# A change to a kernel

A Trainium2 kernel in Tile for eight cores. Each change is traced through the code before it is run; then its result is given, and at the end why.

## The inputs

From the reference program:

~~~python
D_MODEL = 2048
BATCH = 1
SEQ = 256
DEPTH = 1
GLA_HEADS = 4
GLA_DK = D_MODEL // 2 // GLA_HEADS
GLA_DV = D_MODEL // GLA_HEADS
GLA_QK_W = GLA_HEADS * GLA_DK
GLA_V_W = GLA_HEADS * GLA_DV
GLA_LOWRANK = 16
GLA_GATE_NORM = 16.0
GLA_CHUNK = 64
DIL_PATTERNS = ((128, 1), (512, 4), (2048, 16))
DIL_SLOTS = 8
DIL_HEAD_DIM = 128
DIL_W = DIL_SLOTS * DIL_HEAD_DIM
DIL_STEPS = 128
DIL_BLOCK = 128
N_DIL_HEADS = len(DIL_PATTERNS) * DIL_SLOTS
REL_BUCKETS = 32
REL_MAX_DIST = 2048
D_FF = -(-8 * D_MODEL // (3 * 256)) * 256
RMS_EPS = 1e-6
NEG_INF = -1e30
D_IN = 2 * GLA_QK_W + 2 * GLA_V_W + GLA_LOWRANK + 3 * len(DIL_PATTERNS) * DIL_W + 2 * D_MODEL
kernel_name = "hybrid_gla_dilated_gated_merge"
_first_inputs = setup_float32
_narrow_inputs = setup_float32
~~~

The reference program's inputs, by name, type and shape, before any split over the cores:

~~~text
x: bfloat16 [1, 256, 2048]
attn_norm: bfloat16 [1, 2048]
w_in: bfloat16 [1, 2048, 19472]
w_gk_up: bfloat16 [1, 16, 1024]
b_gk: bfloat16 [1, 1024]
gla_norm: bfloat16 [1, 512]
b_gate: bfloat16 [1, 4096]
w_branch_gla: bfloat16 [1, 2048, 2048]
w_branch_dil: bfloat16 [1, 1024, 2048]
w_out: bfloat16 [1, 2048, 2048]
ffn_norm: bfloat16 [1, 2048]
w_ffn_in: bfloat16 [1, 2048, 11264]
w_ffn_out: bfloat16 [1, 5632, 2048]
rel_bias: bfloat16 [32, 24]
final_norm: bfloat16 [2048]
~~~

## The kernel

This version passes the check below.

~~~python
import math
import ml_dtypes
import numpy as np
import concourse.bass as bass
from concourse import mybir
from concourse.replica_groups import get_cc_xor_peer_info
BF = mybir.dt.bfloat16
F32 = mybir.dt.float32
U8 = mybir.dt.uint8
ACTF = mybir.ActivationFunctionType
ALU = mybir.AluOpType
AX = mybir.AxisListType
PE = mybir.EngineType.PE
ENG = {PE, mybir.EngineType.DVE, mybir.EngineType.Activation, mybir.EngineType.Pool}
ALL = ("core_a", "core_b", "hbm")
HEAD = ("core_a", "core_b")
D = 2048
NK = D // 128
FF = 5632
FC = FF // 8
EPS = 1e-6
NEG = -1e30
OFF_K, OFF_V, OFF_G, OFF_LR, OFF_DIL = 1024, 2048, 4096, 6144, 6160
OFF_GA = OFF_DIL + 9 * 1024
OFF_GB = OFF_GA + 2048
DILS = (1, 4, 16)
def input_shard_spec():
    return {
        "w_gk_up": (None, None, HEAD),
        "b_gk": (None, HEAD),
        "gla_norm": (None, "hbm"),
        "w_branch_gla": (None, None, ALL),
        "w_branch_dil": (None, None, ALL),
        "w_out": (None, None, ALL),
        "ffn_norm": (None, ALL),
        "w_ffn_out": (None, None, ALL),
        "final_norm": (ALL,),
    }
def _bucket(dist):
    max_exact = 16
    d = np.maximum(dist, 1).astype(np.float64)
    large = max_exact + (np.log(d / max_exact) / math.log(2048 / max_exact) * 16).astype(np.int64)
    large = np.minimum(large, 31)
    return np.where(dist < max_exact, dist, large).astype(np.int32)
NB = [min(128 * d, 256) // d + 1 for d in DILS]
NB0 = [sum(NB[:g]) for g in range(4)]
def _onehot():
    t = np.zeros((32, NB0[3]), np.float32)
    for g, dil in enumerate(DILS):
        dist = np.arange(NB[g])[::-1] * dil
        t[_bucket(dist), NB0[g] + np.arange(NB[g])] = 1.0
    return t.astype(ml_dtypes.bfloat16)
def kernel(tc, ins, outs):
    nc = tc.nc
    out = outs[0]
    V, S, G, T, SY = nc.vector, nc.scalar, nc.gpsimd, nc.tensor, nc.sync
    pid = nc.partition_id()
    hd = pid // 2
    w_in = ins["w_in"][0].rearrange("(k p) c -> p k c", p=128)
    w_fi = ins["w_ffn_in"][0].rearrange("(k p) (t c) -> p k t c", p=128, t=2)
    x_in = ins["x"][0].rearrange("(t p) c -> p t c", p=128)
    c_onehot = nc.inline_tensor(_onehot(), name="c_onehot")
    jj, ii = np.meshgrid(np.arange(128), np.arange(128), indexing="ij")
    am = ((jj <= ii) & (jj // 64 == ii // 64)).astype(np.uint8)
    c_am = nc.inline_tensor(np.concatenate([am, am], 1), name="c_am")
    qsc = np.ones((8, 128), np.float32)
    qsc[[0, 3, 6]] = 128.0**-0.5
    c_qs = nc.inline_tensor(qsc, name="c_qs")
    bt_dram = nc.dram_tensor("bt_dram", [1, 1536], BF)
    from contextlib import ExitStack
    sync_dep = mybir.DependencyInfo(mybir.DependencyClass.Sync, mybir.DependencyReason.SCHED_ONLY)
    wq = []
    def wload(out_ap, in_ap, depth=3):
        ins_ = SY.dma_start(out=out_ap, in_=in_ap)
        wq.append(ins_.ins)
        while hold:
            tc.add_manual_dep(ins_.ins, hold.pop().name, sync_dep, reason="held until the exchange is out")
        if depth and len(wq) > depth:
            tc.add_manual_dep(ins_.ins, wq[-1 - depth].name, sync_dep, reason="bounded prefetch")
    hold = []
    def gate_after(i):
        hold.append(i.ins)
    def split(pool, col, name):
        n = col.shape[-1]
        hl = pool.tile([128, 2, n], BF, name=name)
        V.tensor_copy(hl[:, 0, :], col[:])
        V.tensor_tensor(hl[:, 1, :], col[:], hl[:, 0, :], ALU.subtract)
        return hl
    def spread(ps_ap, hl, t):
        for v in range(2):
            T.matmul(ps_ap, lhsT=hl[:, v, t : t + 1].to_broadcast([128, 128]), rhs=idb[:], start=v == 0, stop=v == 1)
    fl = lambda ap: ap.rearrange("p a b -> p (a b)")
    GRP = [list(range(8))]
    HS = [slice(0, 128), slice(128, 256)]
    es = ExitStack()
    with es:
        P = es.enter_context(tc.sbuf_pool(name="persist", bufs=1))
        WR = es.enter_context(tc.sbuf_pool(name="wreg", bufs=1))
        PS = es.enter_context(tc.psum_pool(name="ps", bufs=1))
        def psum(shape, dt=F32, tag="mm", name=None):
            return PS.tile(shape, dt, name=name or tag, tag=tag, bufs={"mm": 3, "att": 3, "sc": 1}[tag])
        wQ = WR.tile([128, NK, 256], BF, name="wQ", offset=0)
        wD = WR.tile([128, NK, 1152], BF, name="wD", offset=8192)
        xr = WR.tile([128, 2, D], BF, name="xr", offset=47104)
        wV = WR.tile([128, NK, 256], BF, name="wV", offset=55296)
        wGo = WR.tile([128, NK, 256], BF, name="wGo", offset=63488)
        wF = WR.tile([128, NK, 2 * FC + 64], BF, name="wF", offset=0)
        wX = WR.tile([128, 8, 6, 256], BF, name="wX", offset=47104)
        wG = P.tile([128, NK, 512], BF, name="wG")
        wBd = P.tile([128, 8, 256], BF, name="wBd")
        wBg = P.tile([128, NK, 256], BF, name="wBg")
        wO = P.tile([128, NK, 256], BF, name="wO")
        idb = P.tile([128, 128], BF, name="idb")
        vecT = P.tile([128, 32], F32, name="vecT")
        halfb = P.tile([128, 4], F32, name="halfb")
        hgla = P.tile([128, 2], F32, name="hgla")
        hffn = P.tile([128, 2], F32, name="hffn")
        mhalf = P.tile([128, 2], F32, name="mhalf")
        ones_bf = P.tile([128, 1], BF, name="ones_bf")
        gfin = P.tile([128, 256], BF, name="gfin")
        xT = P.tile([128, 2, 256], F32, name="xT")
        xTg = P.tile([128, 2, 256], F32, name="xTg")
        tgate = P.tile([128, 4, 256], BF, name="tgate")
        t1 = P.tile([128, 2, 256], F32, name="t1")
        x1b = P.tile([128, 2, 256], BF, name="x1b")
        stats_all = P.tile([128, 8, 2], F32, name="stats_all")
        lr_all = P.tile([128, 256], BF, name="lr_all")
        qk2 = P.tile([128, 2, 2, 256], BF, name="qk2")
        m_buf = [P.tile([128, 8, 2, 128], BF, name=f"m_buf{h}") for h in range(2)]
        rx = P.tile([128, 8, 256], BF, name="rx")
        od_all = P.tile([128, 8, 256], BF, name="od_all")
        og_all = [P.tile([128, 8, 2, 128], BF, name=f"og_all{h}") for h in range(2)]
        sq_all = [P.tile([128, 9], F32, name=f"sq_all{h}") for h in range(2)]
        m_all = [t[:] for t in m_buf]
        x1_all = og_all
        cc1 = tc.collective(
            replica_groups=GRP,
            sems=17,
            shared_outs=[stats_all[:], lr_all[:], qk2[:], rx[:], od_all[:]] + m_all + [t[:] for t in og_all] + [t[:, 0:8] for t in sq_all],
        )
        def sender(cc):
            sems = list(cc.sems)
            def send(dst, src, pat, how="repeat"):
                sm = sems.pop(0)
                cc.remote_dma_broadcast_einops(dst, src, remote_sem=sm, **{how: pat})
                cc.wait_inc(sm, 16, acquire=[dst])
            send.take = lambda: sems.pop(0)
            return send
        with tc.sbuf_pool(name="temps", bufs=1) as A, cc1 as cc, tc.manual_schedule(engines=ENG):
            send = sender(cc)
            hT = A.tile([128, NK, 256], BF, name="hT")
            f2k = lambda name, shape: A.tile(shape, F32, name=name, tag="f2k", bufs=5)
            warm = A.tile([128, 128], BF, name="warm")
            V.memset(warm[:], 0.5)
            wact = A.tile([128, 1], BF, name="wact")
            S.copy(wact[:], warm[:, 0:1])
            pw = psum([128, 128], tag="sc")
            def keep_warm(n):
                for _ in range(n):
                    T.matmul(pw[:], lhsT=warm[:], rhs=warm[:], start=True, stop=True)
            def x_load(q, ts=slice(0, 2)):
                SY.dma_start(out=xr[:, ts, q * 512 : q * 512 + 512], in_=x_in[:, ts, q * 512 : q * 512 + 512])
            def col_load(dst, base, n, step, depth=3):
                for k0 in range(0, NK, step):
                    ks = slice(k0, k0 + step)
                    wload(dst[:, ks, :], w_in[:, ks, bass.ds(base, n)], depth)
            G.memset(idb[:], 0.0)
            G.affine_select(out=idb[:], in_=idb[:], compare_op=ALU.not_equal, fill=1.0, base=0, pattern=[[-1, 128]], channel_multiplier=1)
            vecA = A.tile([16, 128], BF, name="vecA")
            S.dma_start(out=vecA[:], in_=ins["attn_norm"][0].rearrange("(r c) -> r c", c=128))
            def q_load(k0, n):
                ks = slice(k0, k0 + n)
                wload(wQ[:, ks, :], w_in[:, ks, bass.ds((pid % 2) * 1024 + hd * 256, 256)], 0)
            for q in range(3):
                x_load(q)
            q_load(0, 2)
            q_load(2, 2)
            q_load(4, 4)
            x_load(3, slice(0, 1))
            x_load(3, slice(1, 2))
            q_load(8, 4)
            q_load(12, 4)
            wlr = A.tile([128, 2, 16], BF, name="wlr")
            SY.dma_start(out=wlr[:], in_=w_in[:, bass.ds(pid * 2, 2), OFF_LR : OFF_LR + 16])
            wgk = A.tile([128, 256], BF, name="wgk")
            for c0 in range(0, 1024, 256):
                col_load(wD[:, :, c0 : c0 + 256], pid * 1024 + OFF_DIL + c0, 256, 8 if c0 else 4, 3 if c0 else 5)
                if c0 == 0:
                    SY.dma_start(out=wgk[:], in_=ins["w_gk_up"][0].unsqueeze(0).to_broadcast([8, 16, 256]))
            col_load(wD[:, :, 1024:1152], pid * 128 + OFF_DIL + 8 * 1024, 128, 8)
            col_load(wV, pid * 256 + OFF_V, 256, 8)
            col_load(wGo, pid * 256 + OFF_G, 256, 8)
            for j, base in enumerate((OFF_GA, OFF_GB)):
                col_load(wG[:, :, j * 256 : j * 256 + 256], pid * 256 + base, 256, 8)
            qs = A.tile([128, 1], F32, name="qs")
            G.dma_start(out=qs[:], in_=c_qs[bass.ds(pid, 1), :].rearrange("a p -> p a"))
            rbt = A.tile([32, 3], BF, name="rbt")
            rbv = ins["rel_bias"].rearrange("b (g s) -> b g s", s=8)
            G.dma_start(out=rbt[:].unsqueeze(2), in_=rbv[:, :, bass.ds(pid, 1)])
            onehot = A.tile([32, NB0[3]], BF, name="onehot")
            G.dma_start(out=onehot[:], in_=c_onehot[:, :])
            vecs = A.tile([10, 128], BF, name="vecs")
            G.dma_start(out=vecs[8:10, :], in_=ins["b_gk"][0].rearrange("(r c) -> r c", c=128))
            G.dma_start(out=vecs[0:2, :], in_=ins["gla_norm"][0].rearrange("(r c) -> r c", c=128))
            G.dma_start(out=vecs[2:4, :], in_=ins["ffn_norm"][0].rearrange("(r c) -> r c", c=128))
            bgv = ins["b_gate"][0].rearrange("(t r c) -> t r c", t=2, c=128)
            G.dma_start(out=vecs[4:6, :], in_=bgv[0, bass.ds(pid * 2, 2), :])
            G.dma_start(out=vecs[6:8, :], in_=bgv[1, bass.ds(pid * 2, 2), :])
            G.memset(mhalf[:], -0.5)
            G.memset(ones_bf[:], 1.0)
            for t_ in sq_all:
                G.memset(t_[:, 8:9], EPS)
            scm = f2k("scm", [128, 8, 64])
            G.memset(scm[:], 1.0)
            G.memset(scm[:, :, 0:1], 0.0)
            keep_warm(29)
            pv = psum([128, 16], BF, tag="mm")
            T.transpose(pv[:], vecA[:], idb[0:16, 0:16])
            V.tensor_copy(vecT[:, 0:16], pv[:])
            def x_transpose(q4, mid=None):
                kts = (q4 * 4, q4 * 4 + 2)
                pts = [psum([128, 2, 256], BF, tag="att" if kt == 6 else "mm") for kt in kts]
                def pair(kt, pt, t):
                    for j in range(2):
                        T.transpose(pt[:, j, t * 128 : t * 128 + 128], xr[:, t, (kt + j) * 128 : (kt + j) * 128 + 128], idb[:])
                if q4 == 3:
                    for t in range(2):
                        for kt, pt in zip(kts, pts):
                            pair(kt, pt, t)
                for kt, pt in zip(kts, pts):
                    if q4 < 3:
                        for t in range(2):
                            pair(kt, pt, t)
                    if mid and kt % 4 == 0:
                        mid()
                    if kt % 4 == 0:
                        V.tensor_tensor(hT[:, kt : kt + 2, :], pt[:], vecT[:, kt : kt + 2].unsqueeze(2).to_broadcast([128, 2, 256]), ALU.mult)
                    else:
                        for j in range(2):
                            S.activation(hT[:, kt + j, :], pt[:, j, :], ACTF.Copy, scale=vecT[:, kt + j : kt + j + 1])
            def proj(ps_ap, wt, ks=range(NK)):
                first = None
                for kt in ks:
                    mi = T.matmul(ps_ap, lhsT=wt(kt), rhs=hT[:, kt, :], start=kt == 0, stop=kt == NK - 1)
                    first = first or mi
                return first
            def proj_tok(ps_ap, t, wt):
                for kt in range(NK):
                    T.matmul(ps_ap, lhsT=hT[:, kt, t * 128 : t * 128 + 128], rhs=wt(kt), start=kt == 0, stop=kt == NK - 1)
            pq = [psum([128, 256], tag="att") for _ in range(2)]
            def qk(ks):
                for d in range(2):
                    proj(pq[d][:], lambda kt: wQ[:, kt, d * 128 : d * 128 + 128], ks)
            x_transpose(0)
            x_transpose(1)
            x_transpose(2, lambda: qk(range(0, 2)))
            for k0 in (2, 4, 6):
                qk(range(k0, k0 + 2))
            x_transpose(3)
            qk(range(8, 12))
            hown = A.tile([128, 2, 256], BF, name="hown")
            V.tensor_copy(hown[:], hT[:, bass.ds(pid * 2, 2), :])
            ss = A.tile([128, 2], F32, name="ss")
            junk = A.tile([128, 8, 256], BF, name="junk", tag="u4")
            junk2 = A.tile([128, 8, 256], BF, name="junk2", tag="z4")
            S.activation(fl(junk[:]), xr[:, 0, :], ACTF.Square, scale=D**-0.5, accum_out=ss[:, 0:1])
            V.scalar_tensor_tensor(fl(junk2[:]), xr[:, 1, :], 1.0 / D, xr[:, 1, :], ALU.mult, ALU.mult, accum_out=ss[:, 1:2])
            rs = A.tile([128, 2], F32, name="rs")
            V.tensor_scalar(ss[:], ss[:], EPS, None, ALU.add)
            G.tensor_tensor(rs[:], ss[:], mhalf[:], ALU.pow)
            rs_hl = split(A, rs, "rs_hl")
            qk(range(12, 16))
            plr = psum([16, 256], tag="att")
            for j in range(2):
                T.matmul(plr[:], lhsT=wlr[:, j, :], rhs=hown[:, j, :], start=j == 0, stop=j == 1)
            lr = A.tile([16, 256], BF, name="lr")
            V.tensor_copy(lr[:], plr[:])
            send(lr_all[:], lr[:], "R p f -> S (R p) f")
            flip = A.tile([128, 128], BF, name="flip")
            G.memset(flip[:], 0.0)
            G.affine_select(out=flip[:], in_=flip[:], compare_op=ALU.not_equal, fill=1.0, base=-127, pattern=[[1, 128]], channel_multiplier=1)
            amask = A.tile([128, 2, 128], U8, name="amask")
            G.dma_start(out=fl(amask[:]), in_=c_am[:, :])
            us = A.tile([128, 8, 256], BF, name="us", tag="u4")
            def unit_out(i, pd):
                V.tensor_tensor(us[:, i, :], pd[:], rbxd[:], ALU.mult)
            def unit(i):
                pd = psum([128, 256])
                proj(pd[:], lambda kt: wD[:, kt, i * 128 : i * 128 + 128])
                unit_out(i, pd)
            pd2 = [psum([128, 256]) for _ in range(2)]
            for ks in (range(0, 4), range(4, 8), range(8, 12), range(12, 16)):
                for i in range(2):
                    proj(pd2[i][:], lambda kt: wD[:, kt, i * 128 : i * 128 + 128], ks)
            prx = psum([128, 2, 128], tag="sc")
            for t in range(2):
                spread(prx[:, t, :], rs_hl, t)
            rbx = A.tile([128, 1, 256], F32, name="rbx")
            V.tensor_copy(rbx[:, 0, :], fl(prx[:]))
            rbxd = A.tile([128, 256], F32, name="rbxd")
            V.tensor_scalar(rbxd[:], rbx[:, 0, :], qs[:, 0:1], None, ALU.mult)
            rbx2 = rbx[:].to_broadcast([128, 2, 256])
            qk_sb = A.tile([128, 2, 256], BF, name="qk_sb")
            for d in range(2):
                V.tensor_tensor(qk_sb[:, d, :], pq[d][:], rbx[:, 0, :], ALU.mult)
            V.tensor_copy(qk2[:, bass.ds(pid % 2, 1)].rearrange("p a b c -> p (a b) c"), qk_sb[:])
            qk_sem = send.take()
            for arm in tc.SwitchCoreId([mybir.EngineType.Pool], n=128):
                peer = get_cc_xor_peer_info(arm.logical, 1, node_id_4=arm.node_id_4)
                cc.remote_dma(
                    qk2[:, arm.logical % 2],
                    qk_sb[:],
                    remote_sem=qk_sem,
                    pid=peer.peer_pid,
                    routing_id=peer.peer_routing_id,
                    dma_engine_mask=peer.peer_dma_mask,
                )
            cc.wait_inc(qk_sem, 16, acquire=[qk2[:]])
            for i in range(2):
                unit_out(i, pd2[i])
            brow = A.tile([1, 3, 512], BF, name="brow")
            G.memset(brow[:], NEG)
            pr = psum([1, NB0[3]], tag="att")
            for g in range(3):
                T.matmul(pr[:, NB0[g] : NB0[g + 1]], lhsT=rbt[:, g : g + 1], rhs=onehot[:, NB0[g] : NB0[g + 1]], start=True, stop=True)
            for g, dil in enumerate(DILS):
                V.tensor_copy(brow[:, g, 256 - (NB[g] - 1) * dil : 257 : dil], pr[:, NB0[g] : NB0[g + 1]])
            G.dma_start(out=bt_dram[:, :], in_=fl(brow[:]))
            BT = A.tile([128, 3, 256], BF, name="BT")
            G.dma_start(out=BT[:], in_=bass.AP(bt_dram, 1, [[1, 128], [512, 3], [1, 256]]))
            unit(2)
            pv2 = psum([128, 10], BF, tag="sc")
            T.transpose(pv2[:], vecs[:], idb[0:10, 0:10])
            V.tensor_copy(vecT[:, 16:26], pv2[:])
            G.tensor_scalar(halfb[:], vecT[:, 20:24], 0.5, None, ALU.mult)
            G.tensor_scalar(hgla[:], vecT[:, 16:18], 0.5, None, ALU.mult)
            G.tensor_scalar(hffn[:], vecT[:, 18:20], 0.5, None, ALU.mult)
            pg = psum([128, 2, 256], tag="att")
            for d in range(2):
                T.matmul(pg[:, d, :], lhsT=wgk[:, d * 128 : d * 128 + 128], rhs=lr_all[:], start=True, stop=True)
            gl = f2k("gl", [128, 2, 256])
            V.tensor_tensor(gl[:], pg[:], rbx2, ALU.mult)
            t_abs = f2k("t_abs", [128, 512])
            for d in range(2):
                S.activation(t_abs[:, d * 256 : d * 256 + 256], gl[:, d, :], ACTF.Abs, bias=vecT[:, 24 + d : 25 + d])
            S.activation(t_abs[:], t_abs[:], ACTF.Exp, scale=-1.0)
            S.activation(t_abs[:], t_abs[:], ACTF.Ln, bias=1.0)
            for d in range(2):
                V.tensor_scalar(gl[:, d, :], gl[:, d, :], vecT[:, 24 + d : 25 + d], 0.0, ALU.add, ALU.min)
            unit(3)
            V.tensor_tensor(t_abs[:], fl(gl[:]), t_abs[:], ALU.subtract)
            bcum = f2k("bcum", [128, 512])
            V.tensor_tensor_scan(bcum[:], fl(scm[:]), t_abs[:], 0.0, ALU.mult, ALU.add)
            eb = f2k("eb", [128, 2, 256])
            S.activation(fl(eb[:]), bcum[:], ACTF.Exp, scale=1.0 / 16)
            enb = f2k("enb", [128, 2, 256])
            S.activation(fl(enb[:]), bcum[:], ACTF.Exp, scale=-1.0 / 16)
            unit(4)
            qe = A.tile([128, 2, 256], BF, name="qe")
            V.scalar_tensor_tensor(qe[:], qk2[:, 0:1].rearrange("p a b c -> p (a b) c"), 1.0 / 16, eb[:], ALU.mult, ALU.mult)
            unit(5)
            ke = A.tile([128, 2, 256], BF, name="ke")
            V.tensor_tensor(ke[:], qk2[:, 1:2].rearrange("p a b c -> p (a b) c"), enb[:], ALU.mult)
            kte = A.tile([128, 8, 64], BF, name="kte")
            ebc = eb[:].rearrange("p d (c i) -> p (d c) i", i=64)
            V.tensor_tensor(kte[:], ke[:].rearrange("p d (c i) -> p (d c) i", i=64), ebc[:, :, 63:64].to_broadcast([128, 8, 64]), ALU.mult)
            unit(6)
            unit(7)
            send(rx[:], us[:], "R p S f -> S p R f", "rearrange")
            vd = A.tile([128, 2, 3, 128], BF, name="vd")
            for t in range(2):
                pd8 = psum([128, 128])
                proj_tok(pd8[:], t, lambda kt: wD[:, kt, 1024:1152])
                S.activation(vd[:, t, 2, :], pd8[:], ACTF.Copy, scale=rs[:, t : t + 1])
            xo = A.tile([128, 2, 256], BF, name="xo")
            V.tensor_copy(xo[:], xr[:, :, bass.ds(pid * 256, 256)])
            for hk in range(2):
                ks = slice(hk * 8, hk * 8 + 8)
                wload(wBg[:, ks], ins["w_branch_gla"][0].rearrange("(k p) c -> p k c", p=128)[:, ks])
            wload(wBd[:], ins["w_branch_dil"][0].rearrange("(k p) c -> p k c", p=128))
            for hk in range(2):
                ks = slice(hk * 8, hk * 8 + 8)
                wload(wO[:, ks], ins["w_out"][0].rearrange("(k p) c -> p k c", p=128)[:, ks])
            def first_f(t_, k4):
                ks = slice(k4, k4 + 4)
                wload(wF[:, ks, t_ * 768 : t_ * 768 + 256], w_fi[:, ks, t_, bass.ds(pid * FC, 256)], 5)
            for k4 in (0, 4):
                first_f(0, k4)
                if k4 == 0:
                    first_f(1, k4)
            ktT = A.tile([128, 2, 256], BF, name="ktT")
            pkt = psum([128, 2, 256], BF, tag="att")
            ktef = kte[:].rearrange("p (d c) i -> p d (c i)", d=2)
            for t in range(2):
                for d in range(2):
                    T.transpose(pkt[:, t, d * 128 : d * 128 + 128], ktef[:, d, t * 128 : t * 128 + 128], idb[:])
            S.copy(fl(ktT[:]), fl(pkt[:]))
            att = A.tile([128, 2, 128], BF, name="att")
            G.memset(att[:], 0.0)
            pa = psum([128, 2, 128], tag="att")
            for t in range(2):
                for d in range(2):
                    T.matmul(pa[:, t, :], lhsT=ke[:, d, t * 128 : t * 128 + 128], rhs=qe[:, d, t * 128 : t * 128 + 128], start=d == 0, stop=d == 1)
            V.copy_predicated(att[:], amask[:], pa[:])
            v_sb = A.tile([128, 2, 256], BF, name="v_sb")
            for t in range(2):
                pvv = psum([128, 256])
                proj_tok(pvv[:], t, lambda kt: wV[:, kt, :])
                S.activation(v_sb[:, t, :], pvv[:], ACTF.Copy, scale=rs[:, t : t + 1])
            p_n = [None, None]
            def scores(qi, tag):
                nj = 128 * (qi + 1)
                psc = psum([128, 4, 256] if qi else [128, 3, 128], tag=tag)
                for g in range(3):
                    T.matmul(psc[:, g, 0:nj], lhsT=flip[:], rhs=BT[:, g, 256 - nj : 256], start=True, stop=False)
                    T.matmul(psc[:, g, 0:nj], lhsT=rx[:, 3 * g, qi * 128 : qi * 128 + 128], rhs=rx[:, 3 * g + 1, 0:nj], start=False, stop=True)
                return psc
            def softmax(qi, psc):
                nj = 128 * (qi + 1)
                mx = A.tile([128, 1], F32, name=f"mx{qi}")
                V.tensor_reduce(mx[:], psc[:, 0:3, 0:nj], AX.XY, ALU.max, negate=True)
                pe_ = A.tile([128, 3, nj], BF, name=f"p{qi}")
                ls = A.tile([128, 1], F32, name=f"ls{qi}")
                S.activation(pe_[:], psc[:, 0:3, 0:nj], ACTF.Exp, bias=mx[:], accum_out=ls[:])
                return pe_, ls
            def normalise(qi, pe_, ls):
                rl = A.tile([128, 1], F32, name=f"rl{qi}")
                V.reciprocal(rl[:], ls[:])
                V.tensor_scalar(fl(pe_[:]), fl(pe_[:]), rl[:], None, ALU.mult)
                p_n[qi] = pe_
            St = A.tile([128, 3, 2, 256], BF, name="St")
            def state_mm(c):
                t, r0 = c // 2, (c % 2) * 64
                pst = psum([128, 2, 256], tag="att")
                for d in range(2):
                    T.matmul(
                        pst[:, d, :],
                        lhsT=ktT[r0 : r0 + 64, t, d * 128 : d * 128 + 128],
                        rhs=v_sb[r0 : r0 + 64, t, :],
                        start=True,
                        stop=True,
                    )
                return pst
            def state_acc(c, pst):
                if c == 0:
                    V.tensor_copy(fl(St[:, 0]), fl(pst[:]))
                else:
                    for d in range(2):
                        V.scalar_tensor_tensor(St[:, c, d], St[:, c - 1, d], ebc[:, d * 4 + c, 63:64], pst[:, d], ALU.mult, ALU.add)
            psc1 = scores(1, "sc")
            psc0 = scores(0, "mm")
            pst = [state_mm(c) for c in range(3)]
            sm1 = softmax(1, psc1)
            state_acc(0, pst[0])
            sm0 = softmax(0, psc0)
            state_acc(1, pst[1])
            state_acc(2, pst[2])
            normalise(1, *sm1)
            normalise(0, *sm0)
            pgo = psum([128, 2, 256])
            proj(pgo[:, 0, :], lambda kt: wGo[:, kt, 0:128])
            pvt = psum([128, 2, 2, 128], BF, tag="att")
            for g in range(2):
                for t in range(2):
                    T.transpose(pvt[:, t, g, :], rx[:, 3 * g + 2, t * 128 : t * 128 + 128], idb[:])
            S.copy(vd[:, :, 0:2, :], pvt[:])
            po = [psum([128, 2, 128], tag="att") for _ in range(2)]
            sqo = A.tile([128, 2, 2, 128], BF, name="sqo")
            for t in range(2):
                for vt in range(2):
                    c0 = 2 * t
                    T.matmul(po[t][:, vt, :], lhsT=v_sb[:, t, vt * 128 : vt * 128 + 128], rhs=att[:, t, :], start=True, stop=False)
                    for c in (c0, c0 + 1):
                        if c == 0:
                            continue
                        for d in range(2):
                            T.matmul(
                                po[t][:, vt, (c % 2) * 64 : (c % 2) * 64 + 64],
                                lhsT=St[:, c - 1, d, vt * 128 : vt * 128 + 128],
                                rhs=qe[:, d, c * 64 : c * 64 + 64],
                                start=False,
                                stop=c == c0 + 1 and d == 1,
                            )
                S.activation(fl(sqo[:, t]), fl(po[t][:]), ACTF.Square, scale=512.0**-0.5)
            proj(pgo[:, 1, :], lambda kt: wGo[:, kt, 128:256])
            pss = psum([128, 2], tag="att")
            for t in range(2):
                for vt in range(2):
                    T.matmul(pss[:, t : t + 1], lhsT=sqo[:, t, vt, :], rhs=ones_bf[:], start=vt == 0, stop=vt == 1)
            st = A.tile([128, 2], F32, name="st")
            V.tensor_copy(st[:], pss[:])
            send(stats_all[:], st[:], "R p f -> S p R f")
            ppt = psum([128, 9, 128], BF, tag="sc")
            pT = A.tile([128, 9, 128], BF, name="pT")
            for g in range(3):
                for jt in range(2):
                    T.transpose(ppt[:, 3 + g * 2 + jt, :], p_n[1][:, g, jt * 128 : jt * 128 + 128], idb[:])
            for g in range(3):
                T.transpose(ppt[:, g, :], p_n[0][:, g, :], idb[:])
            V.tensor_copy(fl(pT[:]), fl(ppt[:]))
            ug = f2k("ug", [128, 2, 256])
            V.tensor_tensor(ug[:], pgo[:], rbx2, ALU.mult)
            tg = A.tile([128, 2, 256], BF, name="tg")
            S.activation(fl(tg[:]), fl(ug[:]), ACTF.Tanh, scale=0.5)
            def late_f(t_, k4):
                ks = slice(k4, k4 + 4)
                wload(wF[:, ks, t_ * 768 + 256 : t_ * 768 + 704], w_fi[:, ks, t_, bass.ds(pid * FC + 256, 448)])
            pga = [None, None]
            def gate_mm(j, ct):
                if ct == 0:
                    pga[j] = psum([128, 2, 256], name=f"pga{j}")
                return proj(pga[j][:, ct, :], lambda kt: wG[:, kt, j * 256 + ct * 128 : 128 + j * 256 + ct * 128])
            def gate_out(j):
                uga = f2k("uga", [128, 2, 256])
                V.tensor_tensor(uga[:], pga[j][:], rbx2, ALU.mult)
                for ct in range(2):
                    S.activation(tgate[:, 2 * j + ct, :], uga[:, ct, :], ACTF.Tanh, scale=0.5, bias=halfb[:, 2 * j + ct : 2 * j + ct + 1])
            gate_mm(1, 0)
            st2 = A.tile([128, 2, 1], F32, name="st2")
            hp = stats_all[:, bass.ds(hd * 2, 2), :].rearrange("p r t -> p t r")
            V.tensor_reduce(st2[:], hp, AX.X, ALU.add)
            rg = A.tile([128, 2], F32, name="rg")
            st3 = A.tile([128, 2], F32, name="st3")
            V.tensor_scalar(st3[:], st2[:, :, 0], EPS, None, ALU.add)
            G.tensor_tensor(rg[:], st3[:], mhalf[:], ALU.pow)
            sg = ug
            V.scalar_tensor_tensor(fl(sg[:]), fl(tg[:]), 1.0, fl(ug[:]), ALU.add, ALU.mult)
            og1 = f2k("og1", [128, 2, 256])
            for t in range(2):
                for vt in range(2):
                    V.scalar_tensor_tensor(
                        og1[:, vt, t * 128 : t * 128 + 128], po[t][:, vt, :], hgla[:, vt : vt + 1], sg[:, vt, t * 128 : t * 128 + 128], ALU.mult, ALU.mult
                    )
                if t == 0:
                    rg_hl = split(A, rg, "rg_hl")
            pod = psum([128, 256], tag="sc")
            for g in range(3):
                for jt in range(2):
                    T.matmul(pod[:, 128:256], lhsT=vd[:, jt, g, :], rhs=pT[:, 3 + g * 2 + jt, :], start=g == 0 and jt == 0, stop=g == 2 and jt == 1)
            for g in range(3):
                T.matmul(pod[:, 0:128], lhsT=vd[:, 0, g, :], rhs=pT[:, g, :], start=g == 0, stop=g == 2)
            od = A.tile([128, 256], BF, name="od")
            S.copy(od[:], pod[:])
            send(od_all[:], od[:], "R p f -> S p R f")
            gate_mm(1, 1)
            px = psum([128, 2, 256], BF, tag="att")
            for ct in range(2):
                for t in range(2):
                    T.transpose(px[:, ct, t * 128 : t * 128 + 128], xo[:, t, ct * 128 : ct * 128 + 128], idb[:])
            prb = psum([128, 2, 128], tag="att")
            for t in range(2):
                spread(prb[:, t, :], rg_hl, t)
            for t in range(2):
                og = A.tile([128, 2, 128], BF, name=f"og{t}")
                oi = V.tensor_tensor(og[:], og1[:, :, HS[t]], prb[:, t : t + 1, :].to_broadcast([128, 2, 128]), ALU.mult)
                send(og_all[t][:], og[:], "R p v f -> S p R v f")
            gate_after(oi)
            for t_, k4 in ((1, 4), (0, 8), (1, 8), (0, 12)):
                first_f(t_, k4)
            gate_out(1)
            S.copy(fl(xT[:]), fl(px[:]))
            gate_mm(0, 0)
            gate_mm(0, 1)
            gate_out(0)
            for ct in range(2):
                S.activation(xTg[:, ct, :], xT[:, ct, :], ACTF.Copy, scale=vecT[:, 18 + ct : 19 + ct])
            def branch_dil(h):
                pb = psum([128, 2, 128], tag="att")
                for ct in range(2):
                    for k in range(8):
                        T.matmul(pb[:, ct, :], lhsT=wBd[:, k, ct * 128 : ct * 128 + 128], rhs=od_all[:, k, HS[h]], start=k == 0, stop=k == 7)
                V.scalar_tensor_tensor(t1[:, :, HS[h]], tgate[:, 2:4, HS[h]], 1.0, pb[:], ALU.add, ALU.mult)
            def branch_gla(h):
                t2 = A.tile([128, 2, 128], F32, name=f"t2{h}")
                mm = A.tile([128, 2, 128], BF, name=f"mm{h}")
                for ct in range(2):
                    pb = psum([128, 128])
                    for k in range(16):
                        T.matmul(pb[:], lhsT=wBg[:, k, ct * 128 : ct * 128 + 128], rhs=og_all[h][:, k // 2, k % 2, :], start=k == 0, stop=k == 15)
                    V.scalar_tensor_tensor(t2[:, ct, :], tgate[:, ct, HS[h]], 1.0, pb[:], ALU.add, ALU.mult)
                    mi = V.tensor_tensor(mm[:, ct, :], t1[:, ct, HS[h]], t2[:, ct, :], ALU.add)
                    c = slice(ct, ct + 1)
                    send(m_all[h][:, :, c, :], mm[:, c, :], "R p v f -> S p R v f")
                gate_after(mi)
                if h == 0:
                    first_f(1, 12)
            branch_dil(0)
            branch_gla(0)
            branch_dil(1)
            branch_gla(1)
            x1qs = []
            def x1_stats(h):
                pq1 = psum([128, 1], tag="att")
                for ct in range(2):
                    T.matmul(pq1[:], lhsT=x1qs[h][:, ct, :], rhs=ones_bf[:], start=ct == 0, stop=ct == 1)
                q1 = A.tile([128, 1], F32, name=f"q1{h}")
                qi = V.tensor_copy(q1[:], pq1[:])
                send(sq_all[h][:, 0:8].unsqueeze(2), q1[:], "R p f -> S p R f")
                return qi
            for h in range(2):
                pbs = [psum([128, 128], tag=tag) for tag in ("mm", "att")]
                x1f = A.tile([128, 2, 128], F32, name=f"x1f{h}")
                xg = A.tile([128, 2, 128], BF, name=f"xg{h}")
                def wo_mm(ct, v):
                    for r in range(8):
                        T.matmul(
                            pbs[ct][:],
                            lhsT=wO[:, 2 * r + v, ct * 128 : ct * 128 + 128],
                            rhs=m_all[h][:, r, v, :],
                            start=v == 0 and r == 0,
                            stop=v == 1 and r == 7,
                        )
                def x1_out(ct):
                    return V.scalar_tensor_tensor(xg[:, ct, :], pbs[ct][:], hffn[:, ct : ct + 1], xTg[:, ct, HS[h]], ALU.mult, ALU.add)
                if h == 0:
                    for ct in range(2):
                        wo_mm(ct, 0)
                        wo_mm(ct, 1)
                        xi = x1_out(ct)
                        send(x1_all[h][:, :, ct : ct + 1, :], xg[:, ct : ct + 1, :], "R p v f -> S p R v f")
                else:
                    for v in range(2):
                        wo_mm(0, v)
                        wo_mm(1, v)
                    x1_stats(0)
                    for ct in range(2):
                        xi = x1_out(ct)
                    send(x1_all[h][:], xg[:], "R p v f -> S p R v f")
                gate_after(xi)
                for ct in range(2):
                    V.scalar_tensor_tensor(x1f[:, ct, :], pbs[ct][:], 0.5, xT[:, ct, HS[h]], ALU.mult, ALU.add)
                x1q = A.tile([128, 2, 128], BF, name=f"x1q{h}")
                S.activation(fl(x1q[:]), fl(x1f[:]), ACTF.Square, scale=D**-0.5)
                S.copy(x1b[:, :, HS[h]], x1f[:])
                x1qs.append(x1q)
                if h == 0:
                    late_f(0, 0)
                else:
                    late_f(0, 4)
            KO = [2 * r + v for v in range(2) for r in range(8)]
            def ffn_mm(h, j, mid=None):
                pgu = psum([128, 2, 128], tag="att" if j == 5 else "mm")
                for q in range(2 if j < 5 else 1):
                    c0 = q * 768 + j * 128
                    for k in KO:
                        T.matmul(pgu[:, q, :], lhsT=wF[:, k, c0 : c0 + 128], rhs=x1_all[h][:, k // 2, k % 2, :], start=k == KO[0], stop=k == KO[-1])
                        if mid and q and k == KO[7]:
                            mid()
                return pgu
            def ffn_rstd(h):
                r2 = P.tile([128, 1], F32, name=f"r2{h}")
                V.tensor_reduce(r2[:], sq_all[h][:], AX.X, ALU.add)
                r3 = P.tile([128, 1], F32, name=f"r3{h}")
                G.tensor_tensor(r3[:], r2[:], mhalf[:, 0:1], ALU.pow)
                return split(P, r3, f"r3_hl{h}")
            pgu00 = ffn_mm(0, 0, lambda: gate_after(x1_stats(1)))
            for t_ in range(2):
                for k4 in (0, 4, 8, 12):
                    if t_ or k4 > 4:
                        late_f(t_, k4)
            wfo = ins["w_ffn_out"][0]
            left = wfo.rearrange("(a b q) c -> b q a c", b=2, q=FC)
            for r in range(8):
                if r == 6:
                    for b in range(2):
                        wload(wX[b * 64 : b * 64 + 64, 0:4, 5, :], left[b, 640:704])
                wload(wX[:, r, 0:5, :], wfo[r * FC : r * FC + 640, :].rearrange("(j p) c -> p j c", p=128))
            SY.dma_start(out=gfin[:], in_=ins["final_norm"][:].partition_broadcast(128))
            r3s = [ffn_rstd(h) for h in range(2)]
        with tc.sbuf_pool(name="ffn", bufs=1, reuse_waits="tile") as Fp:
            hA = [Fp.tile([128, 8, 2, 128], BF, name=f"hA{h}") for h in range(2)]
            hB = [Fp.tile([128, 8, 2, 128], BF, name=f"hB{h}") for h in range(2)]
            hC = [Fp.tile([128, 8, 128], BF, name=f"hC{h}") for h in range(2)]
            h5 = Fp.tile([128, 8, 128], BF, name="h5")
            x2_all = [Fp.tile([128, 8 * (2 * h + 1) + 1], F32, name=f"x2s{h}") for h in range(2)]
            y_all = [Fp.tile([128, 8, 256], BF, name=f"y_all{h}") for h in range(2)]
            cc2 = tc.collective(
                replica_groups=GRP,
                sems=13,
                shared_outs=[t[:] for t in hA + hB + hC + [h5]] + [t[:, 0 : 8 * (2 * h + 1)] for h, t in enumerate(x2_all)] + [t[:] for t in y_all],
                stream="ffn",
            )
            with cc2 as cc, tc.manual_schedule(engines=ENG):
                send = sender(cc)
                def ffn_rb(h):
                    prs = psum([128, 128], tag="att")
                    spread(prs[:], r3s[h], 0)
                    rb = Fp.tile([128, 1, 128], F32, name=f"rb{h}")
                    S.copy(rb[:, 0, :], prs[:])
                    return rb
                def ffn_act(h, pgu, hf_ap, left=False):
                    rb = rbs[h]
                    u = Fp.tile([128, 2, 128], F32, name="u", bufs=2)
                    th = Fp.tile([128, 128], F32, name="th", bufs=2)
                    o = slice(0, 128)
                    if left:
                        o = slice(64 * h, 64 * h + 64)
                        for q in range(2):
                            i = slice(64 * q, 64 * q + 64)
                            V.tensor_tensor(u[o, q, :], pgu[i, 0, :], rb[i, 0, :], ALU.mult)
                    else:
                        V.tensor_tensor(u[:], pgu[:], rb[:].to_broadcast([128, 2, 128]), ALU.mult)
                    S.activation(th[o], u[o, 0, :], ACTF.Tanh, scale=0.5)
                    V.scalar_tensor_tensor(th[o], th[o], 1.0, u[o, 0, :], ALU.add, ALU.mult)
                    V.scalar_tensor_tensor(hf_ap[o], th[o], 0.5, u[o, 1, :], ALU.mult, ALU.mult)
                hfA = [Fp.tile([128, 2, 128], BF, name=f"hfA{h}") for h in range(2)]
                hfB = [Fp.tile([128, 3, 128], BF, name=f"hfB{h}") for h in range(2)]
                hf5 = Fp.tile([128, 128], BF, name="hf5")
                hp = [Fp.tile([128, 4, 128], BF, name=f"hp{h}") for h in range(2)]
                def pack_left(h):
                    src = h5[h * 64 : h * 64 + 64].rearrange("p (a b) f -> p a b f", b=2)
                    for b in range(2):
                        G.tensor_copy(hp[h][b * 64 : b * 64 + 64, :, :], src[:, :, b, :])
                def put_a(h, j, pgu):
                    ffn_act(h, pgu, hfA[h][:, j, :])
                    if j:
                        send(hA[h][:], hfA[h][:], "R p v f -> S p R v f")
                pgu01 = ffn_mm(0, 1)
                rbs = [ffn_rb(0), None]
                put_a(0, 0, pgu00)
                pgu10 = ffn_mm(1, 0)
                put_a(0, 1, pgu01)
                rbs[1] = ffn_rb(1)
                put_a(1, 0, pgu10)
                put_a(1, 1, ffn_mm(1, 1))
                def half_mm(h, j, q):
                    pg1 = psum([128, 128], tag=("mm", "att")[(h + j + q) % 2])
                    c0 = q * 768 + j * 128
                    for k in KO:
                        T.matmul(pg1[:], lhsT=wF[:, k, c0 : c0 + 128], rhs=x1_all[h][:, k // 2, k % 2, :], start=k == KO[0], stop=k == KO[-1])
                    return pg1
                sgs = [Fp.tile([128, 3, 128], F32, name=f"sg{h}") for h in range(2)]
                for h in range(2):
                    for j in range(3):
                        pg1 = half_mm(h, 2 + j, 0)
                        u = Fp.tile([128, 128], F32, name="ug", bufs=2)
                        th = Fp.tile([128, 128], F32, name="thg", bufs=2)
                        V.tensor_tensor(u[:], pg1[:], rbs[h][:, 0, :], ALU.mult)
                        S.activation(th[:], u[:], ACTF.Tanh, scale=0.5)
                        V.scalar_tensor_tensor(th[:], th[:], 1.0, u[:], ALU.add, ALU.mult)
                        V.scalar_tensor_tensor(sgs[h][:, j, :], th[:], 0.5, rbs[h][:, 0, :], ALU.mult, ALU.mult)
                def up(h, j):
                    pu1 = half_mm(h, 2 + j, 1)
                    V.tensor_tensor(hfB[h][:, j, :], pu1[:], sgs[h][:, j, :], ALU.mult)
                    if j == 1:
                        send(hB[h][:], hfB[h][:, 0:2, :], "R p v f -> S p R v f")
                    if j == 2:
                        send(hC[h][:], hfB[h][:, 2, :], "R p f -> S p R f")
                S.copy(wF[:, :, 704:768], wF[:, :, 1408:1472])
                for j in range(3):
                    up(0, j)
                up(1, 0)
                for h in range(2):
                    ffn_act(h, ffn_mm(h, 5), hf5, True)
                send(h5[:], hf5[:], "R p f -> S p R f")
                for j in range(1, 3):
                    up(1, j)
                def h_src(h, r, j):
                    if j < 4:
                        return (hA, hB)[j // 2][h][:, r, j % 2, :]
                    return (hC if j == 4 else hp)[h][:, r, :]
                def out_begin(h, c0, n):
                    pf = psum([128, n], name=f"pf{h}{c0}")
                    for c in range(c0, c0 + n, 128):
                        e = min(c + 128, c0 + n)
                        ct, o = c // 128, c % 128
                        T.matmul(
                            pf[:, c - c0 : e - c0], lhsT=x1b[:, ct, HS[h]], rhs=idb[:, o : o + e - c], start=c == c0, stop=False, skip_group_check=True
                        )
                    return pf
                def out_mm(pf, h, c0, n, rj, end=False):
                    for r, j in rj:
                        T.matmul(pf[:], lhsT=h_src(h, r, j), rhs=wX[:, r, j, c0 : c0 + n], start=False, stop=end and (r, j) == rj[-1], skip_group_check=True)
                def tail_send(h, q, c0, n, pf, s2, last):
                    jk = Fp.tile([128, n], BF, name=f"jk{h}{q}")
                    S.activation(jk[:], pf[:], ACTF.Square, scale=D**-0.5, accum_out=s2[:, q : q + 1])
                    xw = Fp.tile([128, n], BF, name=f"xw{h}{q}")
                    if last:
                        send(x2_all[h][:, 0 : 8 * (2 * h + 1)].rearrange("p (r f) -> p r f", r=8), s2[:], "R p f -> S p R f")
                    xi = V.tensor_tensor(xw[:], pf[:], gfin[:, c0 : c0 + n], ALU.mult)
                    if h and last:
                        for o in late_out:
                            tc.add_manual_dep(o, xi.ins.name, sync_dep, reason="held until the exchange is out")
                    send(y_all[h][:, :, c0 : c0 + n], xw[:], "R p f -> S p R f")
                late_out = []
                def out_rstd(h):
                    r2 = Fp.tile([128, 1], F32, name=f"e2{h}")
                    V.tensor_reduce(r2[:], x2_all[h][:], AX.X, ALU.add)
                    r3 = Fp.tile([128, 1], F32, name=f"e3{h}")
                    S.activation(r2[:], r2[:], ACTF.Sqrt)
                    V.reciprocal(r3[:], r2[:])
                    return r3
                def finish(h, r3):
                    for a, b in ((0, 2), (2, 5), (5, 8)) if h else ((0, 2), (2, 8)):
                        y = fl(y_all[h][:, a:b, :])
                        V.tensor_scalar(y, y, r3[:], None, ALU.mult)
                        oi = SY.dma_start(out=out[0, HS[h], a * 256 : b * 256], in_=y)
                        if h == 0:
                            late_out.append(oi.ins)
                for h in range(2):
                    G.memset(x2_all[h][:, 8 * (2 * h + 1) : 8 * (2 * h + 1) + 1], EPS)
                s20 = Fp.tile([128, 1], F32, name="s20")
                s21 = Fp.tile([128, 3], F32, name="s21")
                for h in range(2):
                    pack_left(h)
                sqw = Fp.tile([128, 1], F32, name="sqw")
                S.activation(sqw[:], mhalf[:, 0:1], ACTF.Sqrt, scale=-1.0)
                PC = ((0, 128), (128, 64), (192, 64))
                pf0 = out_begin(0, 0, 256)
                out_mm(pf0, 0, 0, 256, [(r, j) for r in range(6) for j in range(5)])
                pf1 = out_begin(1, 0, 128)
                early = [(r, j) for j in range(5) for r in range(6)]
                late = [(r, j) for r in (6, 7) for j in range(5)]
                left = [(r, 5) for r in range(4)]
                out_mm(pf1, 1, 0, 128, early)
                out_mm(pf0, 0, 0, 256, left + late, True)
                tail_send(0, 0, 0, 256, pf0, s20, True)
                for q, (c0, n) in enumerate(PC):
                    pf = out_begin(1, c0, n) if q else pf1
                    out_mm(pf, 1, c0, n, (early if q else []) + left + late, True)
                    if q == 0:
                        r30 = out_rstd(0)
                    tail_send(1, q, c0, n, pf, s21, q == 2)
                    if q == 1:
                        finish(0, r30)
                finish(1, out_rstd(1))
~~~

## The check

Each version is built for the chip and then run in the instruction-level simulator with its race detector on. The run must end, and the outputs must be finite and agree with the reference within bounds. A version can fail by a data race, a semaphore race, a deadlock, NaN or inf, wrong values, a read of memory that it has not written, or a refusal by the build. The simulator fills memory that was never written with NaN and refuses most reads of bytes that still belong to an earlier tile. Tile gives a tile its slot at its first write; tiles of one tag take their slots in the order in which the code first writes them, while other ready work may be reordered; a deadlock over slots is found when the kernel is built.

## Change 1, to the kernel above

~~~diff
--- before.py
+++ after.py
@@ -47,7 +47,7 @@
 def _onehot():
     t = np.zeros((32, NB0[3]), np.float32)
     for g, dil in enumerate(DILS):
-        dist = np.arange(NB[g])[::-1] * dil
+        dist = np.arange(NB[g]) * dil
         t[_bucket(dist), NB0[g] + np.arange(NB[g])] = 1.0
     return t.astype(ml_dtypes.bfloat16)
 def kernel(tc, ins, outs):
@@ -276,9 +276,6 @@
             lr = A.tile([16, 256], BF, name="lr")
             V.tensor_copy(lr[:], plr[:])
             send(lr_all[:], lr[:], "R p f -> S (R p) f")
-            flip = A.tile([128, 128], BF, name="flip")
-            G.memset(flip[:], 0.0)
-            G.affine_select(out=flip[:], in_=flip[:], compare_op=ALU.not_equal, fill=1.0, base=-127, pattern=[[1, 128]], channel_multiplier=1)
             amask = A.tile([128, 2, 128], U8, name="amask")
             G.dma_start(out=fl(amask[:]), in_=c_am[:, :])
             us = A.tile([128, 8, 256], BF, name="us", tag="u4")
@@ -324,10 +321,10 @@
             for g in range(3):
                 T.matmul(pr[:, NB0[g] : NB0[g + 1]], lhsT=rbt[:, g : g + 1], rhs=onehot[:, NB0[g] : NB0[g + 1]], start=True, stop=True)
             for g, dil in enumerate(DILS):
-                V.tensor_copy(brow[:, g, 256 - (NB[g] - 1) * dil : 257 : dil], pr[:, NB0[g] : NB0[g + 1]])
+                V.tensor_copy(brow[:, g, 127 : 128 + (NB[g] - 1) * dil : dil], pr[:, NB0[g] : NB0[g + 1]])
             G.dma_start(out=bt_dram[:, :], in_=fl(brow[:]))
             BT = A.tile([128, 3, 256], BF, name="BT")
-            G.dma_start(out=BT[:], in_=bass.AP(bt_dram, 1, [[1, 128], [512, 3], [1, 256]]))
+            G.dma_start(out=BT[:], in_=bass.AP(bt_dram, 0, [[1, 128], [512, 3], [1, 256]]))
             unit(2)
             pv2 = psum([128, 10], BF, tag="sc")
             T.transpose(pv2[:], vecs[:], idb[0:10, 0:10])
@@ -412,16 +409,17 @@
                 nj = 128 * (qi + 1)
                 psc = psum([128, 4, 256] if qi else [128, 3, 128], tag=tag)
                 for g in range(3):
-                    T.matmul(psc[:, g, 0:nj], lhsT=flip[:], rhs=BT[:, g, 256 - nj : 256], start=True, stop=False)
-                    T.matmul(psc[:, g, 0:nj], lhsT=rx[:, 3 * g, qi * 128 : qi * 128 + 128], rhs=rx[:, 3 * g + 1, 0:nj], start=False, stop=True)
+                    T.matmul(psc[:, g, 0:nj], lhsT=rx[:, 3 * g, qi * 128 : qi * 128 + 128], rhs=rx[:, 3 * g + 1, 0:nj], start=True, stop=True)
                 return psc
             def softmax(qi, psc):
                 nj = 128 * (qi + 1)
                 mx = A.tile([128, 1], F32, name=f"mx{qi}")
-                V.tensor_reduce(mx[:], psc[:, 0:3, 0:nj], AX.XY, ALU.max, negate=True)
+                sb = A.tile([128, 3, nj], F32, name=f"sb{qi}")
+                V.tensor_tensor(sb[:], psc[:, 0:3, 0:nj], BT[:, :, nj - 1 :: -1] if nj < 256 else BT[:, :, ::-1], ALU.add)
+                V.tensor_reduce(mx[:], sb[:], AX.XY, ALU.max, negate=True)
                 pe_ = A.tile([128, 3, nj], BF, name=f"p{qi}")
                 ls = A.tile([128, 1], F32, name=f"ls{qi}")
-                S.activation(pe_[:], psc[:, 0:3, 0:nj], ACTF.Exp, bias=mx[:], accum_out=ls[:])
+                S.activation(pe_[:], sb[:], ACTF.Exp, bias=mx[:], accum_out=ls[:])
                 return pe_, ls
             def normalise(qi, pe_, ls):
                 rl = A.tile([128, 1], F32, name=f"rl{qi}")
@@ -443,7 +441,7 @@
                 return pst
             def state_acc(c, pst):
                 if c == 0:
-                    V.tensor_copy(fl(St[:, 0]), fl(pst[:]))
+                    S.copy(fl(St[:, 0]), fl(pst[:]))
                 else:
                     for d in range(2):
                         V.scalar_tensor_tensor(St[:, c, d], St[:, c - 1, d], ebc[:, d * 4 + c, 63:64], pst[:, d], ALU.mult, ALU.add)
@@ -451,12 +449,10 @@
             psc0 = scores(0, "mm")
             pst = [state_mm(c) for c in range(3)]
             sm1 = softmax(1, psc1)
-            state_acc(0, pst[0])
+            for c in range(3):
+                state_acc(c, pst[c])
             sm0 = softmax(0, psc0)
-            state_acc(1, pst[1])
-            state_acc(2, pst[2])
             normalise(1, *sm1)
-            normalise(0, *sm0)
             pgo = psum([128, 2, 256])
             proj(pgo[:, 0, :], lambda kt: wGo[:, kt, 0:128])
             pvt = psum([128, 2, 2, 128], BF, tag="att")
@@ -482,6 +478,7 @@
                                 stop=c == c0 + 1 and d == 1,
                             )
                 S.activation(fl(sqo[:, t]), fl(po[t][:]), ACTF.Square, scale=512.0**-0.5)
+            normalise(0, *sm0)
             proj(pgo[:, 1, :], lambda kt: wGo[:, kt, 128:256])
             pss = psum([128, 2], tag="att")
             for t in range(2):
@@ -813,11 +810,13 @@
                 late = [(r, j) for r in (6, 7) for j in range(5)]
                 left = [(r, 5) for r in range(4)]
                 out_mm(pf1, 1, 0, 128, early)
+                pf2 = out_begin(1, 128, 64)
+                out_mm(pf2, 1, 128, 64, early)
                 out_mm(pf0, 0, 0, 256, left + late, True)
                 tail_send(0, 0, 0, 256, pf0, s20, True)
                 for q, (c0, n) in enumerate(PC):
-                    pf = out_begin(1, c0, n) if q else pf1
-                    out_mm(pf, 1, c0, n, (early if q else []) + left + late, True)
+                    pf = (pf1, pf2)[q] if q < 2 else out_begin(1, c0, n)
+                    out_mm(pf, 1, c0, n, (early if q > 1 else []) + left + late, True)
                     if q == 0:
                         r30 = out_rstd(0)
                     tail_send(1, q, c0, n, pf, s21, q == 2)
~~~

### Trace

1. The hunks in the diff's order.
 - `_onehot`: distances ascend instead of descending; touches `c_onehot` and, through `pr`, `brow`.
 - `flip` goes: a 256-byte tile and two GpSimd instructions.
 - `brow` is written from column 127 upward; the `BT` read of `bt_dram` starts at offset 0.
 - `scores` drops the bias matmul; `softmax` adds F32 tiles `sb1` [128,3,256] and `sb0` [128,3,128] in pool `temps`, read with a reversed `BT`.
 - `state_acc(0)` moves to ScalarE.
 - All three `state_acc` calls precede `softmax(0)`; `normalise(0)` comes after the `po` loop.
 - `pf2` is begun early in tag `mm`.

2. Bias values. `NB` is 129, 65, 17, so the last distances are 128, 256, 256. The write `brow[:, g, 127 : 128 + (NB[g] - 1) * dil : dil]` covers 127..255 (129 elements), 127..383 step 4 (65) and 127..383 step 16 (17). The counts match `pr`, and column 127+dist holds distance dist. `BT[p,g,c]` is now brow[p+c]. The highest flat index is 127+1024+255 = 1406, below 1536.

3. Does the reversed read give query i and key j the right distance? `sb[i,g,j]` takes BT[i,g,nj-1-j] = brow[i+nj-1-j]. The distance is nj-128+i-j, and 127 plus that is nj-1+i-j: equal. For qi=0, i=0, j=0 the index is 127 (distance 0); for j=1 it is 126, which `G.memset(brow[:], NEG)` fills. For qi=1, i=127, j=0 it is 382, distance 255, NEG in all three patterns, as before. In the old code the flip gave brow[384-nj-i+j] = brow[256-dist], the same table. Values agree.

4. Are the new operands legal? `V.tensor_tensor(sb[:], psc..., BT...)` has one PSUM input, one SBUF input and an SBUF output; the Trainium skill's PSUM page allows one PSUM tensor input to VectorE. The slice `nj - 1 :: -1` gives 128 elements, and `::-1` gives 256. The skill's VectorE page names step ±1 among the conditions of its 2×_1P mode. How the builder's slicing turns a negative step into an access pattern is not printed, so that is not settled by these lines.

5. PSUM groups in `scores`. Each (g) is now one matmul with start and stop both true. g=0 and g=1 share a bank for qi=1, but each group closes before the next starts, so clearing the bits loses no sum. `psc[:, 3]` is unwritten and `psc[:, 0:3, ...]` skips it.

6. Does the reordering leave a cycle? VectorE order: sb1 add, max, state_acc(1), state_acc(2), sb0 add, max, normalise(1), and later normalise(0). ScalarE order: Exp 1, copy of `St[:, 0]`, Exp 0, copy to `vd`. state_acc(1) waits for the copy, which follows Exp 1, which waits only for `mx1`. Nothing points back. The three `att` slots hold pst[0..2]; `pvt` and two `po` tiles take them once the accumulations read them, and those do not need later TensorE work. `normalise(0, *sm0)` still precedes the `ppt` transposes that read `p_n[0]`. Closed.

7. `pf2`. Tag `mm` has three slots: pf0, pf1, pf2. TensorE runs pf1 early, pf2 early, pf0's remainder, pf1's remainder, pf2's remainder, then `out_begin(1, 192, 64)`. That fourth tile needs pf0's slot, released by the Square and the `xw` multiply in `tail_send(0, ...)`, which need no TensorE work later than pf0's last matmul. For q=1, `(early if q > 1 else []) + left + late` completes every (r, j) once: 30 early, 4 left, 10 late. Closed.

8. Space, since `sb1` is 3072 bytes and `sb0` 1536 bytes per partition, less 256 for `flip`: +4352. `wreg` ends at wGo: 63488+8192 = 71680.

9. `persist`, with slots rounded to 32 bytes: wG 16384, wBd 4096, wBg 8192, wO 8192 (36864); idb 256, vecT 128, five small tiles 160, gfin 512 (37920); xT, xTg, tgate, t1 at 2048 each (46112); x1b 1024, stats_all 64, lr_all 512, qk2 2048 (49760); m_buf 8192, rx 4096, od_all 4096, og_all 8192 (74336); sq_all 128 and six rstd tiles 192: 74656.

10. `temps` before the change.
 - hT 8192, f2k 10240, warm 256, wact 32, vecA 256, wlr 64, wgk 512: 19552.
 - qs 32, rbt 32, onehot 448, vecs 256, hown 1024, ss 32, u4 4096, z4 4096, rs and rs_hl 64: 29632.
 - lr 512, flip 256, amask 256, rbx, rbxd, qk_sb 3072, brow 3072, BT 1536: 38336.
 - qe, ke, kte 3072, vd 1536, xo 1024, ktT 1024, att 512, v_sb 1024: 46528.
 - mx, ls, rl 192, p1 and p0 2304, St 3072, sqo 1024, st 32, pT 2304, tg 1024: 56480.
 - st2, rg, st3, rg_hl 128, od 512, og 1024, t2 2048, mm 1024, q1 64, x1f 2048, xg 1024, x1q 1024: 65376.

11. Before: 71680+74656+65376 = 211712 bytes. The skill's SBUF page gives 224 KiB active less 16 KiB of DMA-descriptor scratch, about 208 KiB, or 212992 bytes. The passing kernel fits with 1280 to spare. After: 211712+4352 = 216064, which is 3072 over.

12. Can that closing balance be softened? All three pools are open together: `persist` and `wreg` live for the whole kernel, and `temps` spans the first manual schedule. Every tile in `temps` has its own tag except `f2k`, `u4` and `z4`, and `sb0`/`sb1` carry new names, so neither shares a slot with an older tile. The rounding to 32 bytes accounts for only some hundreds of bytes, less than the 3072 excess. The one soft point is the word "about" on the limit.

13. Weighing. Values, ordering, PSUM slots and the tail all trace clean. The extra F32 score tiles carry the SBUF total past the usable limit by 3072 bytes, on every schedule and at build time, before any simulation. The negative-step slice is a second possible refusal of the same kind. The forecast is that the build refuses the kernel for lack of SBUF space.

Verdict before the run: the build refuses it (chance of passing: 25 in 100).

### Result

The version was refused by the build.

~~~text
ValueError: Not enough space for pool "temps" with 68.09375 kb per partition, max_allocated=0 in MemoryType.SB. There was 64.9375 kb per partition left
Pool allocated at kernel.py:186
~~~

## Trying a fix

Steps 10 to 13 found it: the message's 68.09375 kb for `temps` is 69728 bytes, their 65376 + 4352. The 64.9375 kb left is 66496, so it is 3232 over (step 11 said 3072). `sb1` and `sb0` need storage that `temps` already holds: the dead `junk2`'s tag `z4`.

~~~diff
--- before.py
+++ after.py
@@ -415,5 +415,5 @@
                 nj = 128 * (qi + 1)
                 mx = A.tile([128, 1], F32, name=f"mx{qi}")
-                sb = A.tile([128, 3, nj], F32, name=f"sb{qi}")
+                sb = A.tile([128, 3, nj], F32, name=f"sb{qi}", tag="z4")
                 V.tensor_tensor(sb[:], psc[:, 0:3, 0:nj], BT[:, :, nj - 1 :: -1] if nj < 256 else BT[:, :, ::-1], ALU.add)
                 V.tensor_reduce(mx[:], sb[:], AX.XY, ALU.max, negate=True)
~~~

Tag `z4` stays at 4096 bytes, so `temps` falls by 4608 to 65120, 1376 below what is left. `junk2` is never read. The `sb0` add now waits for Exp 1, which the VectorE stream already meets through `state_acc(1)` and the ScalarE copy, so no cycle appears. The message's total includes `sb0` and `sb1`, so tracing likely accepted the reversed slices; their lowering is the remaining risk, and it is small. Chance of passing: 86 in 100.

The patched version passed the check.

The run confirms that sharing `z4` closes the shortage and that the build takes the reversed slices; the patched version was not run on a chip. It cures the fault and keeps all of the change. `sb0` now waits for Exp 1, an order that the VectorE stream already had, so no overlap is given up. Tag `u4`, last held by `us`, is another candidate slot for `sb0`.

## Why change 1 failed

The rule is the check's own: a pool has to fit in the SBUF that the other open pools leave, and in a pool with `bufs=1` each new name given no `tag=` or `offset=` takes a tag, and so space, of its own. Before the change the bias was summed in PSUM inside `scores`, so no F32 score tile existed, and `temps` had 66496 − 65376 = 1120 bytes spare. Dropping `flip` could not pay for two such tiles.

On a chip. The build refuses this version, so no program exists and nothing reaches a chip.

The trace in hindsight. Steps 8 to 11 decided it: the 65376 of step 10 plus the 4352 of step 8 gives the pool's size to the byte.

Step 11 is false in its balance: "1280 to spare" is 1120, and "3072 over" is 3232. Both are 160 off; the limit of 212992 was taken from a page that says about 208 KiB. The 66496 bytes left, with the trace's 146336 for the other two pools, give 212832, and nothing printed says what holds the other 160. Steps 12 and 13 repeat the 3072.

Step 4's doubt is settled: the patched version keeps `BT[:, :, ::-1]` and `nj - 1 :: -1` and passes, so the slice is no second fault. It also keeps the reordered `state_acc`, the deferred `normalise(0, *sm0)` and the early `pf2`.

To carry over. When a change moves a sum from PSUM into new F32 SBUF tiles, add up the open pools in bytes, rounding each slot, before tracing order; a new name in a `bufs=1` pool, given no `bufs=` of its own, costs its full size unless it shares the tag, or through `offset=` the bytes, of a tile that it is never live together with.
